# A change to a kernel

A Trainium2 kernel in Tile. Each change is traced through the code before it is run; then its result is given, and at the end why.

## The inputs

From the reference program:

~~~python
D_MODEL = 1024
BATCH = 1
SEQ = 128
DEPTH = 1
DEC_BATCH = 1
DEC_SEQ = 512
PAST_LEN = 128
GRID_W = 64
D_HYENA = 1024
N_HEADS = 16
HEAD_DIM = 64
D_ATTN = N_HEADS * HEAD_DIM
WIN_ROWS_MAX = 8
WIN_COLS = 16
FILTER_EMB = 33
FILTER_BANDS = (FILTER_EMB - 1) // 2
FILTER_HIDDEN = 64
DECAY_TARGET = 1e-2
FAST_DECAY_PCT = 0.3
SLOW_DECAY_PCT = 1.5
MIN_DECAY = math.log(DECAY_TARGET) / SLOW_DECAY_PCT
MAX_DECAY = math.log(DECAY_TARGET) / FAST_DECAY_PCT
DECAY_SHIFT = 0.05
LN_EPS = 1e-5
ALPHA = (2.0 * DEPTH) ** 0.25
BETA = (8.0 * DEPTH) ** -0.25
D_IN = 4 * D_HYENA + 4 * D_ATTN + 2 * D_MODEL
NEG_INF = -1e30
kernel_name = "hyena_natten_gated_deepnorm_step"
_drawn_inputs = setup_inputs
def setup_inputs(seed: int = 0) -> dict:
    key = jax.random.key(seed)
    ks = jax.random.split(key, 24)
    def nrm(k, shape, s):
        return jax.random.normal(k, shape, jnp.float32) * s
    return {
        "x_prompt": nrm(ks[0], (BATCH, SEQ, D_MODEL), 1.0),
        "x_sample": nrm(ks[1], (DEC_BATCH, DEC_SEQ, D_MODEL), 1.0),
        "c": nrm(ks[2], (DEC_BATCH, D_MODEL), 1.0),
        "cache_k": nrm(ks[3], (DEC_BATCH, DEPTH, PAST_LEN, N_HEADS, HEAD_DIM), 1.0),
        "cache_v": nrm(ks[4], (DEC_BATCH, DEPTH, PAST_LEN, N_HEADS, HEAD_DIM), 1.0),
        "c_ctx": nrm(ks[5], (D_MODEL,), 1.0),
        "w_ada": nrm(ks[6], (DEPTH, D_MODEL, 3 * D_MODEL), 0.5 * D_MODEL ** -0.5),
        "b_ada": nrm(ks[7], (DEPTH, 3 * D_MODEL), 0.02),
        "w_in": nrm(ks[8], (DEPTH, D_MODEL, D_IN), D_MODEL ** -0.5),
        "conv_w": nrm(ks[9], (DEPTH, 3, 3 * D_HYENA), 0.5),
        "conv_b": nrm(ks[10], (DEPTH, 3 * D_HYENA), 0.02),
        "filt_w1": nrm(ks[11], (DEPTH, FILTER_EMB, FILTER_HIDDEN), FILTER_EMB ** -0.5),
        "filt_b1": nrm(ks[12], (DEPTH, FILTER_HIDDEN), 0.1),
        "filt_w2": nrm(ks[13], (DEPTH, FILTER_HIDDEN, FILTER_HIDDEN), FILTER_HIDDEN ** -0.5),
        "filt_b2": nrm(ks[14], (DEPTH, FILTER_HIDDEN), 0.1),
        "filt_w3": nrm(ks[15], (DEPTH, FILTER_HIDDEN, 2 * D_HYENA), 0.1 * FILTER_HIDDEN ** -0.5),
        "filt_freq": 1.0 + nrm(ks[16], (DEPTH, 2, FILTER_HIDDEN), 0.1),
        "hyena_d": nrm(ks[17], (DEPTH, D_HYENA), 0.5),
        "rpb": nrm(ks[18], (DEPTH, N_HEADS, 2 * WIN_ROWS_MAX - 1, 2 * WIN_COLS - 1), 0.1),
        "w_bh": nrm(ks[19], (DEPTH, D_HYENA, D_MODEL), BETA * D_HYENA ** -0.5),
        "w_ba": nrm(ks[20], (DEPTH, D_ATTN, D_MODEL), BETA * D_ATTN ** -0.5),
        "w_out": nrm(ks[21], (DEPTH, D_MODEL, D_MODEL), BETA * D_MODEL ** -0.5),
        "ln_g": 1.0 + nrm(ks[22], (DEPTH, D_MODEL), 0.01),
        "ln_b": nrm(ks[23], (DEPTH, D_MODEL), 0.01),
    }
def setup_inputs(seed=0):
    import zlib
    import numpy as np
    out = dict(_drawn_inputs(seed))
    spreads = {}
    factors = {'c': 2.863,
     'cache_k': 8.0,
     'cache_v': 8.0,
     'conv_w': 3.017,
     'conv_b': 8.0,
     'filt_w1': 4.364,
     'filt_b1': 8.0,
     'filt_w2': 4.569,
     'filt_b2': 8.0,
     'filt_w3': 4.2,
     'filt_freq': 8.0,
     'hyena_d': 4.01,
     'rpb': 8.0,
     'w_bh': 3.058,
     'w_ba': 4.928,
     'w_out': 2.879,
     'ln_g': 5.65,
     'ln_b': 5.817}
    for name, (base, spread) in spreads.items():
        noise = np.random.default_rng([zlib.crc32(name.encode()), seed]).standard_normal(out[name].shape)
        drawn = base * np.exp(spread * noise) if base else spread * noise
        out[name] = __import__('jax').numpy.asarray(drawn.astype(out[name].dtype))
    for name, factor in factors.items():
        out[name] = (out[name] * factor).astype(out[name].dtype)
    return out
~~~

## The kernel

This version passes the check below. Parts that the changes do not touch are left out, as marked.

~~~python
import math
from contextlib import ExitStack
import numpy as np
import concourse.bass as bass
import concourse.tile as tile
from concourse import mybir
from concourse._compat import with_exitstack
F32 = mybir.dt.float32
F32R = mybir.dt.float32r
AF = mybir.ActivationFunctionType
ALU = mybir.AluOpType
PSUM = bass.MemoryType.PSUM
D = 1024
LP = 128
LS = 512
NK = 8
NT = 640
HALF = 320
PC = 0
SC = 128
ALPHA = 2.0 ** 0.25
LN_EPS = 1e-5
BIG = 1e30
T_Q, T_K, T_V, T_GA, T_MH, T_MA, T_BH, T_BA, T_WO = 32, 40, 48, 56, 64, 72, 80, 88, 96
KEYW = (24, 32, 32, 24)
TM_OFF = (0, 320, 704)
TM_LEN = 1024
@with_exitstack
def tile_hyena_natten_step(ctx: ExitStack, tc: tile.TileContext, a, o):
    nc = tc.nc
    P = 128
    def f(ap):
        return ap.bitcast(F32)
    def fr(ap):
        return ap.bitcast(F32R)
    def two(t):
        return t.rearrange("p (a b) -> p a b", a=2)
    pinned = [True]
    last = []
    def load_to(dst, src):
        ins = nc.sync.dma_start(dst, src)
        last[:] = [ins]
        if pinned[0]:
            tc.keep_in_program_order(ins)
    def weave(main, side, n_main, n_side):
        done, taken = 0, 0
        for _ in main:
            done += 1
            while taken * n_main < done * n_side:
                if next(side, StopIteration) is StopIteration:
                    break
                taken += 1
        for _ in side:
            pass
    left, right = ctx.enter_context(ExitStack()), ctx.enter_context(ExitStack())
    const = left.enter_context(tc.tile_pool(name="const", bufs=1))
    wp = left.enter_context(tc.tile_pool(name="wp", bufs=2))
    yhp = left.enter_context(tc.tile_pool(name="yhp", bufs=1))
    hp = right.enter_context(tc.tile_pool(name="hp", bufs=1, side="right"))
    ps_mm = ctx.enter_context(tc.tile_pool(name="ps_mm", bufs=2, space=PSUM))
    ps_ax = ctx.enter_context(tc.tile_pool(name="ps_ax", bufs=4, space=PSUM))
    def aux(name):
        return ps_ax.tile([P, 512], F32, tag="aux", name=name)
    def split(dst_h, dst_l, src, eng=None):
        hi = nc.scalar.activation(dst_h, src, AF.Copy)
        return hi, (eng or nc.vector).tensor_tensor(dst_l, src, f(dst_h), op=ALU.subtract)
    def load(name, shape):
        t = const.tile(shape, F32, tag=name, name=name)
        nc.scalar.dma_start(t[:], a[name])
        return t
    def row(pool, tag, name, dt=F32, bufs=NK + 1):
        return pool.tile([P, NT], dt, tag=tag, bufs=bufs, name=name)
    cc = const.tile([P, NK, 2], F32, tag="cc", name="cc")
    load_to(cc[:], a["cc"])
    hH = hp.tile([P, NK, NT], F32R, tag="hH", name="hH")
    hL = hp.tile([P, NK, NT], F32R, tag="hL", name="hL")
    st = const.tile([P, NK, 32], F32, tag="st", name="st")
    mod = const.tile([P, 2, NK, 2], F32, tag="mod", name="mod")
    early, raws, banks = {}, {}, {}
    def wraw(i):
        raws[i] = wp.tile([P, 1024], F32, tag="raw", name=f"raw{i}")
        load_to(raws[i][:], a["wall"][i])
    def wtile(i, eng=None, dst=None):
        if i in early:
            return early.pop(i)
        if i not in raws:
            wraw(i)
        if dst is None:
            wh = wp.tile([P, 1024], F32R, tag="wh", name=f"wh{i}")
            wl = wp.tile([P, 1024], F32R, tag="wl", name=f"wl{i}")
            dst = [wh[:]], [wl[:]]
        raw, n = raws.pop(i), 1024 // len(dst[0])
        for j, (wh, wl) in enumerate(zip(*dst)):
            split(wh, wl, raw[:, n * j : n * j + n], eng)
        return [[w[c // n][:, c % n : c % n + P] for c in range(0, 1024, P)] for w in dst]
    def mm3(out, lh, ll, rh, rl, start=True, stop=True):
        nc.tensor.matmul(out, lh, rh, start=start, stop=False, skip_group_check=True)
        nc.tensor.matmul(out, lh, rl, start=False, stop=False, skip_group_check=True)
        nc.tensor.matmul(out, ll, rh, start=False, stop=stop, skip_group_check=True)
    def bank(i, ps_pair=None):
        if ps_pair:
            return (*ps_pair, None)
        both = ps_mm.tile([P, 2, 512], F32, tag="mm", name=f"mm{i}")
        return both[:, 0], both[:, 1], both
    def accumulate(ps, w, k, xh, xl):
        for wt, x, first, last in ((w[0], xh, True, False), (w[0], xl, False, False), (w[1], xh, False, True)):
            for hf in range(2):
                nc.tensor.matmul(
                    ps[hf][:, :HALF], wt[k], x[:, hf * HALF : (hf + 1) * HALF],
                    start=(first and k == 0), stop=(last and k == NK - 1), skip_group_check=True,
                )
    def proj(i, xh=None, xl=None, eng=None):
        if i in banks:
            return banks.pop(i)
        w = wtile(i, eng)
        ps = bank(i)
        for k in range(NK):
            accumulate(ps, w, k, xh[k] if xh else hH[:, k], xl[k] if xl else hL[:, k])
        return ps
    out = {"yh": {}}
    hy = ctx.enter_context(ExitStack())
    hyc = hy.enter_context(tc.tile_pool(name="hyc", bufs=1, side="right"))
    hid = hyc.tile([P, 640], F32R, tag="hid", name="hid")
    hw = hy.enter_context(tc.tile_pool(name="hw", bufs=1, side="right"))
    hwa_stack = ctx.enter_context(ExitStack())
    hwa = hwa_stack.enter_context(tc.tile_pool(name="hwa", bufs=1))
    def temp(tag, name, bufs=1):
        return hw.tile([P, NT], F32, tag=tag, bufs=bufs, name=name)
    def hidden_loads():
        for name, shape in (("fs1", [64, 2]), ("fw2", [64, P]), ("fs2", [P, 2]), ("fw1", [33, 64])):
            out[name] = const.tile(shape, F32, tag=name, name=name)
            nc.scalar.dma_start(out[name][:], a[name])
        out["zemb"] = temp("u", "zemb", 4)[:33]
        nc.scalar.dma_start(out["zemb"], a["zemb"])
    C1 = 6.28125
    C2 = 0.0019350051879882812
    C3 = float(np.float32(2 * math.pi - C1 - C2))
    MAGIC = 12582912.0
    def sin_layer(n, fs, w, src, dst):
        ar = temp("e", f"arg{n}")[:n]
        kr = temp("plus", f"turns{n}")[:n]
        for hf in range(2):
            hs = slice(hf * 320, hf * 320 + 320)
            ps = aux(f"ps_f{n}{hf}")
            nc.tensor.matmul(ps[:n, :320], w[:], src[:, hs], start=True, stop=True)
            nc.vector.tensor_scalar(ar[:, hs], ps[:n, :320], fs[:n, 0:1], fs[:n, 1:2], op0=ALU.add, op1=ALU.mult)
        nc.vector.tensor_scalar(kr, ar, 1.0 / (2 * math.pi), MAGIC, op0=ALU.mult, op1=ALU.add)
        nc.vector.tensor_scalar_add(kr, kr, -MAGIC)
        for c in (C1, C2, C3):
            nc.vector.scalar_tensor_tensor(ar, kr, -c, ar, op0=ALU.mult, op1=ALU.add)
        nc.vector.tensor_scalar(ar, ar, 3.1415925, -3.1415925, op0=ALU.min, op1=ALU.max)
        nc.scalar.activation(dst, ar, AF.Sin)
    def hidden1():
        out["hf1"] = temp("u", "hf1", 4)[:64]
        sin_layer(64, out["fs1"], out["fw1"], out["zemb"], out["hf1"])
    def hidden2():
        hf2 = temp("minus", "hf2")[:]
        sin_layer(P, out["fs2"], out["fw2"], out["hf1"], hf2)
        nc.scalar.activation(hid[:], hf2, AF.Copy)
        nc.vector.tensor_tensor(hid[64:], hf2[64:], f(hid[64:]), op=ALU.subtract)
    th0 = const.tile([P, 2 * NK], F32, tag="th0", name="th0")
    ccf = cc[:].rearrange("p k c -> p (k c)")
    nc.scalar.activation(th0[:], ccf, AF.Tanh, scale=0.5)
    nc.vector.scalar_tensor_tensor(th0[:], th0[:], 1.0, ccf, op0=ALU.add, op1=ALU.mult)
    nc.gpsimd.memset(st[:], 0.0)
    nc.vector.tensor_scalar_mul(st[:, :, 0:2], th0[:].rearrange("p (k c) -> p k c", c=2), 0.5)
    def ada(ch, ps, raw):
        load_to(raw, a["wada"][ch])
        for t in range(2):
            for j in range(4):
                kt = 4 * t + j
                nc.tensor.matmul(
                    ps[32 * j : 32 * j + 32, :], st[:, kt, :], raw[:, P * kt : P * kt + P],
                    start=(t == 0), stop=(t == 1), skip_group_check=True, tile_position=(0, 32 * j),
                )
    def prologue():
        backlog = []
        def work(n):
            for i, k in backlog[:n]:
                accumulate(banks[i], early[i], k, hH[:, k], hL[:, k])
            del backlog[:n]
        def begin(i, dst=None, ps_pair=None):
            early[i] = wtile(i, dst=dst)
            banks[i] = bank(i, ps_pair)
        for n in ("bss", "sel"):
            out[n] = load(n, a[n].shape)
        nc.vector.tensor_scalar_add(out["bss"][:, 1], out["bss"][:, 1], 1.0)
        hidden_loads()
        for n in ("convw", "hyd", "ident"):
            out[n] = load(n, a[n].shape)
        WORK = ((0, 0, 0), (0, 1, 0), (1, 1, 1), (1, 2, 2), (1, 1, 1), (1, 1, 1), (1, 1, 1), (1, 1, 1))
        ready = []
        for k in range(NK):
            psa = aux(f"adaT{k}")
            wt = hw.tile([P, 2048], F32, tag="XWFXWFXW"[k], name=f"ada{k}")
            for part in range(2):
                ada(part * 8 + k, psa[:, part * P : part * P + P], wt[:, 1024 * part : 1024 * part + 1024])
                work(WORK[k][part])
            row_ = hwa.tile([P, 2 * P], F32, tag="fb", bufs=2, name=f"row{k}")
            nc.scalar.activation(row_[:], psa[:, : 2 * P], AF.Copy)
            xt = row(yhp, "yh", f"xt{k}")
            load_to(xt[:], a["xT"][:, k])
            if k == 0:
                begin(0)
            if k == 1:
                begin(8)
            if k == 2:
                w1 = [row(yhp, "yh", f"w1_{i}", F32R)[:, :512] for i in range(4)]
                begin(1, (w1[:2], w1[2:]), (aux("mm1lo"), aux("mm1hi")))
            if k == 7:
                w9 = hw.tile([P, 2, 1024], F32R, tag="X", name="w9")
                early[9] = wtile(9, dst=([w9[:, 0]], [w9[:, 1]]))
            work(WORK[k][2])
            psm = aux(f"modT{k}")
            for c in range(2):
                nc.tensor.matmul(
                    psm[:, c * 2 : c * 2 + 2], row_[:, c * P : c * P + P], out["sel"][:, 0:2],
                    start=True, stop=True, skip_group_check=True,
                )
            nc.vector.tensor_tensor(
                mod[:, :, k, :], psm[:, 0:4].rearrange("p (s c) -> p s c", s=2),
                out["bss"][:, :, k : k + 1].to_broadcast([P, 2, 2]), op=ALU.add,
            )
            hx = hwa.tile([P, NT], F32, tag="cv", bufs=2, name=f"hx{k}")
            for c, s0, n in ((0, PC, LP), (1, SC, LS)):
                nc.vector.tensor_scalar(
                    hx[:, s0 : s0 + n], xt[:, s0 : s0 + n], mod[:, 1, k, c : c + 1], mod[:, 0, k, c : c + 1],
                    op0=ALU.mult, op1=ALU.add,
                )
            split(hH[:, k], hL[:, k], hx[:], nc.vector if k % 2 else nc.gpsimd)
            if k == 1:
                hidden1()
            if k == 5:
                hidden2()
            ready.append(k)
            backlog += [(i, j) for i, k0 in ((0, 0), (8, 1), (1, 2)) for j in ready if k >= k0 and (j == k or k == k0)]
        load_filter(0)
        dft_consts()
        work(len(backlog))
    dftH = hyc.tile([P, 2, 5, 2, P], F32R, tag="dftH", name="dftH")
    dftL = hyc.tile([P, 2, 5, 2, P], F32R, tag="dftL", name="dftL")
    ndH = hyc.tile([P, 2, P], F32R, tag="ndH", name="ndH")
    ndL = hyc.tile([P, 2, P], F32R, tag="ndL", name="ndL")
    def dft_consts():
        raw = hw.tile([P, 2560], F32, tag="F", name="draw")
        for i in range(2):
            load_to(raw[:, i * 1280 : i * 1280 + 1280], a["dft"][:, i * 1280 : i * 1280 + 1280])
        for i in range(4):
            cs = slice(i * 640, i * 640 + 640)
            for ins in split(dftH[:].rearrange("p a b c d -> p (a b c d)")[:, cs], dftL[:].rearrange("p a b c d -> p (a b c d)")[:, cs], raw[:, cs], nc.gpsimd):
                tc.keep_in_program_order(ins)
        for nd, src in ((ndH, dftH), (ndL, dftL)):
            nc.scalar.activation(nd[:], f(src[:, 0, 3]), AF.Copy, scale=-1.0)
    def dft_pair(ps, cls, c_src, s_src):
        for i, (sh, sl) in enumerate((c_src, s_src)):
            mm3(ps[i], dftH[:, 0, cls, i, :], dftL[:, 0, cls, i, :], sh, sl)
    pre = {}
    def load_decay(q, cls):
        pre[q, cls] = hwa.tile([P, 256], F32, tag="dec", bufs=2, name=f"dec{q}_{cls}")
        load_to(pre[q, cls][:], a["decay"][:, q, cls])
    def load_filter(q):
        pre[q] = hwa.tile([P, 512], F32, tag="sd", bufs=2, name=f"w3_{q}")
        load_to(pre[q][:], a["fw3"][:, q])
        load_decay(q, 0)
        load_decay(q, 2)
    def filter_spectrum(q):
        if q not in pre:
            load_filter(q)
        w3 = pre[q]
        w3h = hwa.tile([P, 512], F32R, tag="w3h", name=f"w3h_{q}")
        w3l = hwa.tile([P, 512], F32R, tag="w3l", name=f"w3l_{q}")
        split(w3h[:], w3l[:], w3[:])
        def src(cls):
            ps = aux(f"fl{q}_{cls}")
            hs = hid[:, cls * P : cls * P + P]
            nc.tensor.matmul(ps[:], hs, w3h[:], start=True, stop=False)
            nc.tensor.matmul(ps[:], hs, w3l[:], start=False, stop=True)
            if (q, cls) not in pre:
                load_decay(q, cls)
            dec = pre[q, cls]
            fb = hwa.tile([P, 2, 256], F32, tag="fb", bufs=2, name=f"fb{q}_{cls}")
            nc.vector.tensor_tensor(fb[:], two(ps[:]), dec[:].unsqueeze(1).to_broadcast([P, 2, 256]), op=ALU.mult)
            if cls in (0, 4):
                nc.gpsimd.memset(fb[0:1, 1, :], 0.0)
            sd = hwa.tile([P, 2, 256], F32, tag="sd", bufs=2, name=f"sd{q}_{cls}")
            nc.gpsimd.tensor_tensor(sd[:, 0], fb[:, 0], fb[:, 1], op=ALU.add)
            nc.gpsimd.tensor_tensor(sd[:, 1], fb[:, 0], fb[:, 1], op=ALU.subtract)
            sh = hw.tile([P, 2, 256], F32R, tag="shl", bufs=4, name=f"sh{q}_{cls}")
            sl = hw.tile([P, 2, 256], F32R, tag="shl", bufs=4, name=f"sl{q}_{cls}")
            split(sh[:], sl[:], sd[:])
            return (sh[:, 0], sl[:, 0]), (sh[:, 1], sl[:, 1])
        s0 = src(0)
        yield
        x = hw.tile([P, 10, 256], F32, tag="F", name=f"F{q}")
        out[f"F{q}"] = x
        pa = aux(f"fa{q}")
        dft_pair((pa[:, 0:256], pa[:, 256:512]), 0, *s0)
        nc.scalar.activation(x[:, 0:6:5], two(pa[:]), AF.Copy)
        yield
        s2 = src(2)
        yield
        pb = aux(f"fb{q}")
        dft_pair((pb[:, 0:256], pb[:, 256:512]), 2, *s2)
        nc.vector.tensor_tensor(x[:, 1:7:5], x[:, 0:6:5], two(pb[:]), op=ALU.add)
        nc.vector.tensor_tensor(x[:, 3:8:4], x[:, 0:6:5], two(pb[:]), op=ALU.subtract)
        yield
        pc = pd = None
        for cls in (1, 3):
            cs, ds = src(cls)
            yield
            first = cls == 1
            if first:
                pc = aux(f"fc{q}")
                pd = aux(f"fd{q}")
            for dst, i, (sh, sl), neg, lead in (
                (pc[:, :256], 0, cs, False, True), (pc[:, 256:], 1, ds, False, False),
                (pd[:, :256], 1, cs, not first, True), (pd[:, 256:], 0, ds, not first, False),
            ):
                lh, ll = (ndH[:, i], ndL[:, i]) if neg else (dftH[:, 0, cls, i], dftL[:, 0, cls, i])
                mm3(dst, lh, ll, sh, sl, start=first and lead, stop=not first)
            yield
        nc.vector.tensor_tensor(x[:, 0:6:5], x[:, 1:7:5], two(pc[:]), op=ALU.add)
        nc.vector.tensor_tensor(x[:, 1:7:5], x[:, 1:7:5], two(pc[:]), op=ALU.subtract)
        nc.vector.tensor_tensor(x[:, 2:9:6], x[:, 3:8:4], two(pd[:]), op=ALU.add)
        nc.vector.tensor_tensor(x[:, 3:8:4], x[:, 3:8:4], two(pd[:]), op=ALU.subtract)
        yield
        s4 = src(4)
        yield
        pp = aux(f"fp{q}")
        dft_pair((pp[:, 0:256], pp[:, 256:512]), 4, *s4)
        nc.scalar.activation(x[:, 4:10:5], two(pp[:]), AF.Copy)
        yield
    N_FILTER = 11
    zss = []
    for i in range(2):
        zs = hwa.tile([P, 644], F32, tag=f"zs{i}", name=f"zs{i}")
        nc.gpsimd.memset(zs[:, 0:1], 0.0)
        nc.gpsimd.memset(zs[:, 129:130], 0.0)
        nc.gpsimd.memset(zs[:, 642:643], 0.0)
        zss.append(zs)
    def conv_tile(i, dst):
        lo, hi, both = proj(i, eng=nc.gpsimd)
        convw = out["convw"]
        zs = zss[0]
        zss.reverse()
        nc.scalar.activation(zs[:, 1:129], lo[:, :LP], AF.Copy)
        nc.scalar.activation(zs[:, 130:322], lo[:, LP:HALF], AF.Copy)
        nc.scalar.activation(zs[:, 322:642], hi[:, :HALF], AF.Copy)
        parts = ((two(dst), both[:, :, :HALF]),) if both else ((dst[:, :HALF], lo[:, :HALF]), (dst[:, HALF:], hi[:, :HALF]))
        for d, z in parts:
            nc.scalar.activation(d, z, AF.Identity, scale=convw[:, i, 1:2], bias=convw[:, i, 3:4])
        for c0, z0, n in ((PC, 0, LP), (SC, 129, LS)):
            for c, sh in ((0, 0), (2, 2)):
                d = dst[:, c0 : c0 + n]
                nc.vector.scalar_tensor_tensor(
                    d, zs[:, z0 + sh : z0 + sh + n], convw[:, i, c : c + 1], d, op0=ALU.mult, op1=ALU.add
                )
    def gate_tile(i, dst, eng=None):
        ps = proj(i, eng=eng)[2]
        nc.scalar.activation(two(dst), ps[:, :, :HALF], AF.Tanh, scale=0.5)
        nc.vector.scalar_tensor_tensor(two(dst), two(dst), 1.0, ps[:, :, :HALF], op0=ALU.add, op1=ALU.mult)
    def quarter_head(q):
        us = []
        out[f"u{q}"] = us
        for i in range(2):
            n = 2 * q + i
            u = hw.tile([P, NT], F32, tag="u", bufs=4, name=f"u{n}")
            x1 = hwa.tile([P, NT], F32, tag="cv", bufs=2, name=f"x1_{n}")
            conv_tile(n, u[:])
            yield
            conv_tile(8 + n, x1[:])
            nc.gpsimd.tensor_tensor(u[:], u[:], x1[:], op=ALU.mult)
            us.append(u)
            yield
    half_done = set()
    def gate_conv(n):
        if n in half_done:
            yh = out["yh"][n]
            nc.gpsimd.tensor_tensor(yh[:], yh[:], out[f"u{n // 2}"][n % 2][:], op=ALU.mult)
        half_done.add(n)
    def quarter_tail(q):
        yh = out["yh"]
        for i in range(2):
            n = 2 * q + i
            x0 = hwa.tile([P, NT], F32, tag="cv", bufs=2, name=f"x0_{n}")
            conv_tile(16 + n, x0[:])
            yield
            yh[n] = row(yhp, "yh", f"yh{n}")
            gate_tile(24 + n, yh[n][:], nc.gpsimd)
            nc.gpsimd.tensor_tensor(yh[n][:], yh[n][:], x0[:], op=ALU.mult)
            gate_conv(n)
            yield
    def long_conv(q):
        us, F, ident = out[f"u{q}"], out[f"F{q}"], out["ident"]
        def src(cls):
            ps = aux(f"ut{q}_{cls}")
            for i in range(2):
                s = us[i][:, SC + cls : SC + LS : 4] if cls < 4 else us[i][:, PC : PC + LP]
                nc.tensor.transpose(ps[:, i * P : i * P + P], s, ident[:])
            uh = hw.tile([P, 256], F32R, tag="uhl", bufs=4, name=f"uh{q}_{cls}")
            ul = hw.tile([P, 256], F32R, tag="uhl", bufs=4, name=f"ul{q}_{cls}")
            split(uh[:], ul[:], ps[:, :256])
            return (uh[:], ul[:]), (uh[:], ul[:])
        X = hw.tile([P, 10, 256], F32, tag="X", name=f"X{q}")
        e = hw.tile([P, 4, 256], F32, tag="e", name=f"e_X{q}")
        plus = hw.tile([P, 4, 256], F32, tag="plus", name=f"pl_X{q}")
        minus = hw.tile([P, 4, 256], F32, tag="minus", name=f"mi_X{q}")
        for g in range(2):
            srcs = [src(2 * g), src(2 * g + 1)]
            yield
            pc = aux(f"c{g}_X{q}")
            psn = aux(f"s{g}_X{q}")
            for i in range(2):
                dft_pair((pc[:, 256 * i : 256 * i + 256], psn[:, 256 * i : 256 * i + 256]), 2 * g + i, *srcs[i])
            if g == 0:
                nc.scalar.activation(e[:, 0:2], two(pc[:]), AF.Copy)
                nc.scalar.activation(e[:, 2:4], two(psn[:]), AF.Copy)
            else:
                nc.vector.tensor_tensor(plus[:, 0:2], e[:, 0:2], two(pc[:]), op=ALU.add)
                nc.vector.tensor_tensor(minus[:, 0:4:3], e[:, 0:2], two(pc[:]), op=ALU.subtract)
                nc.vector.tensor_tensor(plus[:, 2:4], e[:, 2:4], two(psn[:]), op=ALU.add)
                nc.vector.tensor_tensor(minus[:, 1:3], e[:, 2:4], two(psn[:]), op=ALU.subtract)
            yield
        s4 = src(4)
        pp = aux(f"p_X{q}")
        dft_pair((pp[:, 0:256], pp[:, 256:512]), 4, *s4)
        nc.scalar.activation(X[:, 4:10:5], two(pp[:]), AF.Copy)
        nc.vector.tensor_tensor(X[:, 0:6:5], plus[:, 0:4:2], plus[:, 1:4:2], op=ALU.add)
        nc.vector.tensor_tensor(X[:, 1:7:5], plus[:, 0:4:2], plus[:, 1:4:2], op=ALU.subtract)
        yield
        nc.vector.tensor_tensor(X[:, 2:9:6], minus[:, 0:2], minus[:, 2:4], op=ALU.add)
        nc.vector.tensor_tensor(X[:, 3:8:4], minus[:, 0:2], minus[:, 2:4], op=ALU.subtract)
        yield
        W = hw.tile([P, 10, 256], F32, tag="W", name=f"W{q}")
        nc.vector.tensor_tensor(W[:, 0:5], X[:, 0:5], F[:, 5:10], op=ALU.mult)
        nc.gpsimd.tensor_tensor(W[:, 5:10], X[:, 5:10], F[:, 0:5], op=ALU.mult)
        yield
        nc.vector.tensor_tensor(X[:], X[:], F[:], op=ALU.mult)
        yield
        R = out[f"R{q}"] = X
        out[f"W{q}"] = W
# ... lines 442 to 444 left out
    def long_conv_back(q):
        us, ident, hyd, R, W = out[f"u{q}"], out["ident"], out["hyd"], out[f"R{q}"], out[f"W{q}"]
        ab = hw.tile([P, 4, 256], F32, tag="plus", name=f"ab{q}")
        gd = hw.tile([P, 4, 256], F32, tag="minus", name=f"gd{q}")
# ... lines 449 to 462 left out
        ye = hw.tile([P, 4, 256], F32, tag="e", name=f"ye{q}")
        yp = hw.tile([P, 256], F32, tag="minus", name=f"yep{q}")
        for g, rs_ in enumerate(((0, 2), (1, 3), (4,))):
            pb = aux(f"yb{q}_{g}")
            dst = ye[:, 2 * g : 2 * g + 2] if g < 2 else yp[:]
            for i, r in enumerate(rs_):
                s = pq[:, r : r + 6 : 5] if r < 4 else R[:, 4:10:5]
                ph = hw.tile([P, 2, 256], F32R, tag="shl", bufs=4, name=f"ph{q}_{r}")
                pl = hw.tile([P, 2, 256], F32R, tag="shl", bufs=4, name=f"pl{q}_{r}")
# ... lines 472 to 498 left out
    N_CONV, N_BACK = 10, 9
    def braid(x, y):
        gens = [x, y]
        while gens:
            for g in list(gens):
                if next(g, StopIteration) is StopIteration:
                    gens.remove(g)
                else:
                    yield
    def chain(*gens):
        for g in gens:
            yield from g
# ... lines 511 to 519 left out
    def rows(h):
        return slice(64 * h, 64 * h + 64)
    KP = slice(768, 896)
    def blocked(ps, name, keys=False):
        t = out["slots_l"].tile([P, 896 if keys else 640], F32, tag="blk", bufs=2, name=name)
        if keys:
            ck = a["ck"][int(name[2:])]
            load_to(t[:, 0:P], ck)
            load_to(t[:, 640:768], ck)
        nc.scalar.activation(t[:, KP] if keys else t[:, :LP], ps[:, 0, PC : PC + LP], AF.Copy)
        dst = t[:, P : P + LS].rearrange("p (b r c) -> p r b c", b=8, r=8)
        nc.scalar.activation(dst[:, 0:3], ps[:, 0, SC:HALF].rearrange("p (r b c) -> p r b c", r=3, b=8), AF.Copy)
        nc.scalar.activation(dst[:, 3:8], ps[:, 1, :320].rearrange("p (r b c) -> p r b c", r=5, b=8), AF.Copy)
        return t
    def blk(b, n):
        return slice(LP + 64 * b, LP + 64 * (b + n))
    SLOT = dict(q0=NT, q1=NT, kh0=896, kh1=896, kl0=896, kl1=896, v=768)
    def slot(j, tag, dt, name):
        pool = out["slots_l"] if j % 2 == 0 else out["slots_r"]
        return pool.tile([P, SLOT[tag]], dt, tag=tag, name=name)
    def qkv_pair(j):
# ... lines 541 to 543 left out
        for h in range(2):
# ... lines 545 to 549 left out
            )
            q.append(t)
        yield
        kb = blocked(proj(T_K + j)[2], f"kb{j}", True)
        nc.sync.dma_start(o["new_kT"][j], kb[:, KP])
        for h in range(2):
# ... lines 556 to 560 left out
            for d in range(2):
                nc.vector.tensor_tensor(tl[rows(d)], src, f(th[rows(h)]), op=ALU.subtract)
            kk.append((th, tl))
        yield
        vb = blocked(proj(T_V + j)[2], f"vb{j}")
# ... lines 566 to 577 left out
    def hand_over():
        yield from quarter_tail(3)
        hwa_stack.close()
        out["slots_l"] = left.enter_context(tc.tile_pool(name="slots_l", bufs=1))
        yield from qkv_pair(0)
# ... lines 583 to 585 left out
    yap = tail.enter_context(tc.tile_pool(name="yap", bufs=1, side="right"))
    ya = [row(yap, "ya", f"ya{j}") for j in range(NK)]
    ac = ctx.enter_context(ExitStack())
    at = ac.enter_context(tc.tile_pool(name="at", bufs=1, side="right"))
    out["slots_r"] = at
    mask = at.tile([P, 640], F32, tag="mask", name="mask")
    load_to(mask[:], a["mask"])
    tms = []
    for i in range(2):
        tm = at.tile([P, TM_LEN], F32, tag=f"tm{i}", name=f"tm{i}")
        for c in (0, 576, 896):
            nc.gpsimd.memset(tm[:, c : c + P], 0.0)
        tms.append(tm)
    def bias_tile(hd):
        tb = at.tile([P, 256], F32, tag="tb", bufs=2, name=f"tb{hd}")
        load_to(tb[:], a["rpbT"][hd])
        tm = tms[hd % 2]
        for off, m0, n, t0 in ((TM_OFF[0] + P, 0, 192, 64), (TM_OFF[1], 192, 256, 0), (TM_OFF[2], 448, 192, 0)):
            nc.gpsimd.tensor_tensor(tm[:, off : off + n], mask[:, m0 : m0 + n], tb[:, t0 : t0 + n], op=ALU.subtract)
        return tm
    CHUNKS = (
        ((0, P, 192), (4, 64, 128), (None, P, 0)),
# ... lines 608 to 611 left out
    SPANS = (
# ... lines 613 to 617 left out
    def probs(q, kk, tm, b, name):
# ... lines 619 to 627 left out
        p = at.tile([P, 384], F32, tag="p", bufs=6, name=f"p{name}")
        sm = at.tile([P, 3], F32, tag="sm", bufs=8, name=f"sm{name}")
# ... lines 630 to 634 left out
        nc.gpsimd.tensor_scalar_mul(p[:, :n], p[:, :n], sm[:, 2:3])
        return p
    def transposed(p, b, name):
        pt = aux(f"pt{name}")
        for i, (g, k, c0) in enumerate(CHUNKS[b]):
            nc.tensor.transpose(pt[:, i * P : i * P + P], p[:, c0 : c0 + P], ident[:])
        ptS = at.tile([P, 384], F32, tag="pts", bufs=4, name=f"pts{name}")
        nc.scalar.activation(ptS[:], pt[:, :384], AF.Copy)
        return ptS
    def pvm(dst, lhs, rhs, start, stop):
        nc.tensor.matmul(dst, lhs, rhs, start=start, stop=stop, skip_group_check=True)
    def attend(j):
        q, kk = out[f"qkv{j}"]
        v = out[f"v{j}"]
        cv = at.tile([P, P], F32, tag="cacheV", bufs=2, name=f"cv{j}")
        load_to(cv[:], a["cv"][:, j * P : j * P + P])
        tm = [bias_tile(2 * j + h) for h in range(2)]
        ops = None
        def finish(b, ps):
            nonlocal ops
            if ops is None:
                ops = aux(f"o{j}")
            pts = [transposed(ps[h], b, f"{j}_{h}_{b}") for h in range(2)]
            for i, (g, k, _) in enumerate(CHUNKS[b]):
                for h in range(2):
                    lhs = cv[:, rows(h)] if g is None else v[:k, g * P + 64 * h : g * P + 64 * h + 64]
                    pvm(ops[rows(h), b * P : b * P + P], lhs, pts[h][:k, i * P : i * P + P], i == 0, i == 2)
# ... lines 662 to 666 left out
        p = at.tile([P, 2, P], F32, tag="p", bufs=6, name=f"pp{j}")
        sm = at.tile([P, 3, 2], F32, tag="smp", bufs=2, name=f"smp{j}")
# ... lines 669 to 683 left out
        ptS = at.tile([P, 2 * P], F32, tag="pts", bufs=4, name=f"ptsp{j}")
# ... lines 685 to 702 left out
    N_ATT = 11
    def gate_a(j):
        out[f"sg{j}"] = sg = at.tile([P, NT], F32, tag="sg", bufs=2, name=f"sg{j}") if j else row(yhp, "yh", "sg0")
        gate_tile(T_GA + j, sg[:])
        yield
    def mix_h():
        for n, tag in enumerate(("q0", "q1", "kh0", "kh1", "kl0", "kl1", "v", "blk")):
            ps = proj(T_MH + n)[2]
            if tag == "blk":
                th = out["slots_l"].tile([P, NT], F32, tag="blk", bufs=2, name="m7")
            else:
                th = slot(0, tag, F32, f"mh{n}")
            nc.scalar.activation(two(th[:, :NT]), ps[:, :, :HALF], AF.Tanh, scale=0.5)
            out[f"mh{n}"] = th
            yield
# ... lines 718 to 725 left out
    mp = tail.enter_context(tc.tile_pool(name="mp", bufs=1, side="right"))
    lp = left.enter_context(tc.tile_pool(name="lp", bufs=1))
    gpart = lp.tile([P, D], F32, tag="gpart", name="gpart")
    yhH = [row(lp, "yhH", f"yhH{n}", F32R, NK) for n in range(NK)]
    yhL = []
    for n in range(NK):
        yhL.append(row(yhp, "yh", f"yhL{n}", F32R))
        split(yhH[n][:], yhL[n][:], yh[n][:], nc.gpsimd if n % 3 == 2 else None)
    yaH = [row(mp, "yaH", f"yaH{n}", F32R, NK) for n in range(NK)]
    yaL = []
    def gate_rows():
        for pair in range(2):
            ps = aux(f"gate{pair}")
            for i in range(4):
                raw = wp.tile([P, D], F32, tag="raw", name=f"gate{pair}{i}")
                ada(16 + 4 * pair + i, ps[:, i * P : i * P + P], raw[:])
                yield
            nc.scalar.activation(gpart[:, pair * 512 : pair * 512 + 512], ps[:], AF.Copy)
    side = gate_rows()
    for n in range(NK):
        th = out[f"mh{n}"][:, :NT]
        ps = proj(T_BH + n, yhH, yhL)[2]
        nc.vector.scalar_tensor_tensor(two(th), two(th), 1.0, ps[:, :, :HALF], op0=ALU.add, op1=ALU.mult)
        yaL.append(row(yap, "ya", f"yaL{n}", F32R))
        split(yaH[n][:], yaL[n][:], ya[n][:], nc.gpsimd)
        next(side, None)
    mH, mL = yhH, yhL
    gbc = lp.tile([P, 2, D], F32, tag="gbc", name="gbc")
    eps = lp.tile([P, 1], F32, tag="eps", name="eps")
    nc.gpsimd.memset(eps[:], LN_EPS)
    def gate_bias():
        selr = lp.tile([P, 2], F32R, tag="selr", name="selr")
        nc.scalar.activation(selr[:], sel[:], AF.Copy, scale=0.25)
        b0 = wp.tile([P, D], F32, tag="raw", name="b0")
        load_to(b0[:], a["rows"][0:1].to_broadcast([P, D]))
        gt = out["slots_l"].tile([P, 2, 384], F32R, tag="blk", bufs=2, name="gt")
        for c0, n in ((0, 384), (384, 384), (768, 256)):
# ... lines 763 to 770 left out
    def mix_a(n):
        ps = proj(T_MA + n)[2]
        th = mp.tile([P, NT], F32, tag="th", bufs=2, name=f"mta{n}")
        nc.scalar.activation(two(th[:]), ps[:, :, :HALF], AF.Tanh, scale=0.5)
        return th
    nxt = mix_a(0)
    for n in range(NK):
# ... lines 778 to 786 left out
    woh = lp.tile([P, D], F32R, tag="woh", name="woh")
    wol = lp.tile([P, D], F32R, tag="wol", name="wol")
    wohH = hp.tile([P, 5, D], F32R, tag="hH", name="wohH")
    wolH = hp.tile([P, 5, D], F32R, tag="hL", name="wolH")
    for k in range(NK):
        raw = wp.tile([P, D], F32, tag="raw", name=f"wo{k}")
        load_to(raw[:], a["wall"][T_WO + k])
        if k == 0:
            wo.append((woh[:], wol[:]))
        elif k < 6:
            wo.append((wohH[:, k - 1], wolH[:, k - 1]))
        else:
            wh = wp.tile([P, D], F32R, tag="wh", name=f"woh{k}")
            wl = wp.tile([P, D], F32R, tag="wl", name=f"wol{k}")
            wo.append((wh[:], wl[:]))
        split(*wo[k], raw[:])
    tail.close()
    fin = ctx.enter_context(tc.tile_pool(name="fin", bufs=1, side="right"))
    bc = fin.tile([P, 2, D], F32, tag="bc", name="bc")
    def out_tile(t, split_cols):
# ... lines 807 to 810 left out
        else:
            ps = ps_mm.tile([P, 2, 512], F32, tag="mm", name=f"out{t}")
            parts = [[(ps[:, hf], hf * 512, 512) for hf in range(2)]]
        for part in parts:
            for k in range(NK):
                wh, wl = wo[k]
                for m, w, first, last in ((mH, wh, True, False), (mH, wl, False, False), (mL, wh, False, True)):
                    for dst, c, n in part:
                        ins = nc.tensor.matmul(
                            dst, m[k][:, c0 : c0 + P], w[:, c : c + n],
                            start=(first and k == 0), stop=(last and k == NK - 1), skip_group_check=True,
                        )
                        if split_cols and first and k == 0:
                            tc.keep_in_program_order(ins)
        return [x for part in parts for x in part]
    def norm_tile(t, ps, last):
        x = fin.tile([P, D], F32, tag="x", bufs=2, name=f"x{t}")
        load_to(x[:], a["xB"][t])
        r = fin.tile([P, D], F32, tag="r", bufs=2, name=f"r{t}")
        st6 = fin.tile([P, 3, 6], F32, tag="st6", bufs=2, name=f"st6_{t}")
# ... lines 831 to 836 left out
        mv = fin.tile([P, 5], F32, tag="mv", bufs=2, name=f"mv{t}")
# ... lines 838 to 857 left out
    for i in range(2):
        load_to(bc[:, i], a["rows"][i + 1 : i + 2].to_broadcast([P, D]))
    for t in range(5):
        ps = out_tile(t, ((0, 512), (512, 256), (768, 256)) if t == 4 else ())
        norm_tile(t, ps, t == 4)
def _host_constants():
    f32 = np.float32
    zs, decs = [], []
    for L in (LS, LP):
# ... lines 867 to 876 left out
        else:
            zs.append(z)
            decs.append(dec)
    zemb = np.ascontiguousarray(np.concatenate(zs, 0).T)
    decay = np.stack(decs).reshape(5, 128, 4, 256).transpose(1, 2, 0, 3)
    k = np.arange(128) + 0.5
# ... lines 883 to 898 left out
    for m0, w, lo in ((0, 24, np.maximum(qc - 8, 0)), (192, 32, qc), (448, 24, 8 + np.minimum(qc - 8, 0))):
# ... lines 900 to 902 left out
        mask[:, m0 : m0 + 8 * w][ok] = 0.0
    c = dict(zemb=zemb, decay=decay, dft=dft.reshape(128, -1), sel=sel, mask=mask, ident=np.eye(128))
    return {n: np.ascontiguousarray(v, dtype=f32) for n, v in c.items()}
def _linspace(start, stop, n):
    f32 = np.float32
    step = np.arange(n - 1, dtype=f32) / f32(n - 1)
    out = f32(start) * (f32(1) - step) + f32(stop) * step
    return np.concatenate([out, [f32(stop)]]).astype(f32)
def _layout(inp):
    g = {n: np.asarray(v) for n, v in inp.items()}
    x = np.concatenate([g["x_prompt"][0], g["x_sample"][0]], axis=0)
    def ktiles(w):
        n = w.shape[1] // 128
        return w.reshape(8, 128, n, 128).transpose(2, 1, 0, 3).reshape(n, 128, 1024)
    w_in = g["w_in"][0]
    wall = np.concatenate(
# ... lines 919 to 922 left out
    fr = g["filt_freq"][0]
    fs2 = np.stack([b2, fr[1]], axis=1)
    w2 = g["filt_w2"][0]
    convw = np.concatenate([g["conv_w"][0], g["conv_b"]], axis=0).reshape(4, 24, 128).transpose(2, 1, 0)
# ... lines 927 to 931 left out
    out = dict(
        xT=x.T.reshape(8, 128, 640).transpose(1, 0, 2), xB=x.reshape(5, 128, 1024),
        cc=np.stack([g["c_ctx"], g["c"][0]], axis=1).reshape(8, 128, 2).transpose(1, 0, 2),
        wada=ktiles(g["w_ada"][0]), bss=b_ada[:2048].reshape(2, 8, 128).transpose(2, 0, 1),
        rows=np.stack([b_ada[2048:], g["ln_g"][0], g["ln_b"][0]]),
        wall=wall, convw=convw, hyd=g["hyena_d"][0].reshape(8, 128).T,
        fw1=g["filt_w1"][0], fw2=np.concatenate([w2, w2], axis=1), fw3=np.concatenate([w3, w3], axis=0),
        fs1=np.stack([b1, fr[0]], axis=1), fs2=np.concatenate([fs2, fs2], axis=0),
        rpbT=rpbT, ck=ck, cv=g["cache_v"][0, 0].reshape(128, 1024),
    )
    return {n: np.ascontiguousarray(v) for n, v in out.items()}
_OUTS = dict(y=(5, 128, 1024), new_kT=(8, 128, 128), new_v=(128, 1024))
def kernel(**inputs):
# ... lines 945 to 948 left out
    a = {n: nc.dram_tensor(n, v.shape, mybir.dt.from_np(v.dtype), kind="ExternalInput").ap() for n, v in arrays.items()}
    o = {n: nc.dram_tensor(n, s, F32, kind="ExternalOutput").ap() for n, s in _OUTS.items()}
# ... lines 951 to 954 left out
    new_k = np.ascontiguousarray(r["new_kT"].reshape(1024, 128).T).reshape(1, 1, 128, 16, 64)
    return (
        np.ascontiguousarray(y[:128]).reshape(1, 128, 1024), np.ascontiguousarray(y[128:]).reshape(1, 512, 1024),
        new_k, r["new_v"].reshape(1, 1, 128, 16, 64),
    )
~~~

## The check

Each version is built for the chip and then run in the instruction-level simulator with its race detector on. The run must end, and the outputs must be finite and agree with the reference within bounds. A version can fail by a data race, a semaphore race, a deadlock, NaN or inf, wrong values, a read of memory that it has not written, or a refusal by the build. The simulator fills memory that was never written with NaN and refuses most reads of bytes that still belong to an earlier tile. Tile gives a tile its slot at its first write; tiles of one tag take their slots in the order in which the code first writes them, while other ready work may be reordered; a deadlock over slots is found when the kernel is built.

## Change 1, to the kernel above

~~~diff
--- before.py
+++ after.py
@@ -64,10 +64,10 @@
     def split(dst_h, dst_l, src, eng=None):
         hi = nc.scalar.activation(dst_h, src, AF.Copy)
         return hi, (eng or nc.vector).tensor_tensor(dst_l, src, f(dst_h), op=ALU.subtract)
+    smalls = []
     def load(name, shape):
-        t = const.tile(shape, F32, tag=name, name=name)
-        nc.scalar.dma_start(t[:], a[name])
-        return t
+        out[name] = const.tile(shape, F32, tag=name, name=name)
+        smalls.append((out[name][:], a[name]))
     def row(pool, tag, name, dt=F32, bufs=NK + 1):
         return pool.tile([P, NT], dt, tag=tag, bufs=bufs, name=name)
     cc = const.tile([P, NK, 2], F32, tag="cc", name="cc")
@@ -127,11 +127,10 @@
     def temp(tag, name, bufs=1):
         return hw.tile([P, NT], F32, tag=tag, bufs=bufs, name=name)
     def hidden_loads():
-        for name, shape in (("fs1", [64, 2]), ("fw2", [64, P]), ("fs2", [P, 2]), ("fw1", [33, 64])):
-            out[name] = const.tile(shape, F32, tag=name, name=name)
-            nc.scalar.dma_start(out[name][:], a[name])
         out["zemb"] = temp("u", "zemb", 4)[:33]
-        nc.scalar.dma_start(out["zemb"], a["zemb"])
+        smalls.append((out["zemb"], a["zemb"]))
+        for name, shape in (("fw1", [33, 64]), ("fs1", [64, 2]), ("fw2", [64, P]), ("fs2", [P, 2])):
+            load(name, shape)
     C1 = 6.28125
     C2 = 0.0019350051879882812
     C3 = float(np.float32(2 * math.pi - C1 - C2))
@@ -166,6 +165,8 @@
     nc.vector.tensor_scalar_mul(st[:, :, 0:2], th0[:].rearrange("p (k c) -> p k c", c=2), 0.5)
     def ada(ch, ps, raw):
         load_to(raw, a["wada"][ch])
+        if smalls:
+            load_to(*smalls.pop(0))
         for t in range(2):
             for j in range(4):
                 kt = 4 * t + j
@@ -183,13 +184,12 @@
             early[i] = wtile(i, dst=dst)
             banks[i] = bank(i, ps_pair)
         for n in ("bss", "sel"):
-            out[n] = load(n, a[n].shape)
-        nc.vector.tensor_scalar_add(out["bss"][:, 1], out["bss"][:, 1], 1.0)
+            load(n, a[n].shape)
         hidden_loads()
         for n in ("convw", "hyd", "ident"):
-            out[n] = load(n, a[n].shape)
-        WORK = ((0, 0, 0), (0, 1, 0), (1, 1, 1), (1, 2, 2), (1, 1, 1), (1, 1, 1), (1, 1, 1), (1, 1, 1))
-        ready = []
+            load(n, a[n].shape)
+        WORK = ((0, 0, 0), (0, 0, 0), (0, 1, 0), (1, 1, 1), (1, 2, 2), (1, 1, 1), (1, 1, 1), (1, 1, 1))
+        ready, late = [], []
         for k in range(NK):
             psa = aux(f"adaT{k}")
             wt = hw.tile([P, 2048], F32, tag="XWFXWFXW"[k], name=f"ada{k}")
@@ -198,6 +198,8 @@
                 work(WORK[k][part])
             row_ = hwa.tile([P, 2 * P], F32, tag="fb", bufs=2, name=f"row{k}")
             nc.scalar.activation(row_[:], psa[:, : 2 * P], AF.Copy)
+            if k == 0:
+                nc.vector.tensor_scalar_add(out["bss"][:, 1], out["bss"][:, 1], 1.0)
             xt = row(yhp, "yh", f"xt{k}")
             load_to(xt[:], a["xT"][:, k])
             if k == 0:
@@ -228,14 +230,17 @@
                     op0=ALU.mult, op1=ALU.add,
                 )
             split(hH[:, k], hL[:, k], hx[:], nc.vector if k % 2 else nc.gpsimd)
-            if k == 1:
+            if k == 2:
                 hidden1()
             if k == 5:
                 hidden2()
             ready.append(k)
-            backlog += [(i, j) for i, k0 in ((0, 0), (8, 1), (1, 2)) for j in ready if k >= k0 and (j == k or k == k0)]
+            arrive = [(i, j) for i, k0 in ((0, 0), (8, 1), (1, 2)) for j in ready if k >= k0 and (j == k or k == k0)]
+            backlog += late
+            late = arrive
         load_filter(0)
         dft_consts()
+        backlog += late
         work(len(backlog))
     dftH = hyc.tile([P, 2, 5, 2, P], F32R, tag="dftH", name="dftH")
     dftL = hyc.tile([P, 2, 5, 2, P], F32R, tag="dftL", name="dftL")
~~~

### Trace

1. The diff, hunk by hunk.
 - `load`: no DMA is issued. It stores the const tile in `out[name]` and appends a (dst, src) pair to `smalls`; it returns nothing.
 - `hidden_loads`: `zemb` (tag "u") and fw1, fs1, fw2, fs2 are queued in that order.
 - `ada`: after the raw load, one `smalls` entry goes out through `load_to`, on the sync queue and pinned.
 - `prologue` start: bss, sel, convw, hyd, ident are queued, the bss add is removed there, `WORK` is shifted and `late` is added.
 - Trip k=0: the bss add moves behind the two `ada` calls.
 - Loop end: `hidden1` moves from k=1 to k=2, and arrivals enter `backlog` one trip late. After the loop `backlog += late` precedes the final `work`.

2. Names. `load` refers to `out`, which is bound by `out = {"yh": {}}` after the definition but before `prologue` is defined, so the closure finds it when called. The printed callers of `load` are two loops in `prologue` and one in `hidden_loads`, and none uses a return value. `late` and `arrive` are locals of `prologue`. `backlog += late` extends the same list that `work` mutates with `del backlog[:n]`, so no second list appears.

3. Which trip loads each constant? `smalls` fills as bss, sel, zemb, fw1, fs1, fw2, fs2, convw, hyd, ident: ten entries. `ada` runs twice per trip and pops one each time.
 - k=0: bss, sel.
 - k=1: zemb, fw1.
 - k=2: fs1, fw2.
 - k=3: fs2, convw.
 - k=4: hyd, ident.
 - k=5 to 7: the list is empty, and `if smalls:` skips. The later `ada` calls in `gate_rows` also find it empty.

4. Is any constant read in the trace before its DMA is traced? Tile derives its dependencies from that order, so such a read would see unwritten bytes.
 - bss: the DMA is in the first `ada` of k=0. The add `out["bss"][:, 1] + 1.0` follows both `ada` calls, and the `mod` add reads bss after that in the same trip. The add still runs once.
 - sel: the DMA is in the second `ada` of k=0; the first read is the `modT0` matmul, later in that trip.
 - `hidden1` at k=2 reads fs1, fw1 and zemb, at pops five, four and three; the last of these leaves in `ada(2, ...)`, part 0. The call stands at the end of trip 2. At the old place, k=1, fs1 would have been missing, and the move is what covers it.
 - `hidden2` at k=5 reads fs2 (k=3), fw2 (k=2) and hf1 (k=2).
 - convw, hyd and ident are read in `conv_tile`, `long_conv` and `long_conv_back`, not inside `prologue`. The line that calls `prologue` is left out, but those readers already needed `out["convw"]` and the others to exist.
 Every printed read follows its write.

5. Are the DMAs legal? Destinations are SBUF const tiles or `zemb`'s first 33 partitions, sources are DRAM, F32 to F32, with no cast. The Trainium skill's DMA page places DMAs from both SP and ACT on HWDGE and orders them only by the completion semaphore. Moving queue therefore gives no implicit order and loses none that mattered: Tile makes a wait for each reader, including the read-modify-write of bss.

6. Can a pinned small load block the sync queue behind a slot? Const tags have one tile each, so their slot is free at once. zemb takes the first of four "u" slots; hf1 takes the second at k=2. No small load waits for a release. The neighbours on the queue are raw weight loads, whose slots are freed by `ada` matmuls, which need only `st`. xt5 needs a "yh" slot: xt0 to xt4 plus four w1 tiles fill nine, so it waits for hx0. hx0 needs `mod` from bss and sel, and both were issued in trip 0, ahead of xt5. No cycle.

7. The backlog by hand. Arrivals are:
 - k=0: (0,0).
 - k=1: (0,1), (8,0), (8,1).
 - k=2: (0,2), (8,2), (1,0), (1,1), (1,2).
 - k=3 to 7: three each.
 That is 1+3+5+15 = 24, three weights times eight k tiles. An arrival of trip k becomes usable in trip k+2.
 - k=0 and 1: `WORK` is zero and the list is empty.
 - k=2: one, (0,0), in part 1.
 - k=3: three, one at a time.
 - k=4: 1+2+2 = 5.
 - k=5, 6, 7: three each, for arrivals 3, 4, 5.
 - After the loop: arrivals 6 and 7, six pairs, by `work(len(backlog))`.
 1+3+5+9+6 = 24, so nothing is lost or repeated.

8. Is the accumulation order kept? Start is set at k==0 and stop at k==7. For weight 8 the pairs run 0, 1, 2 to 7; weight 1 starts (1,0), (1,1), (1,2). The list is FIFO and `late` is appended whole, so k==0 comes first and k==7 last in every bank. `banks[8]` begins at k=1 with first use at k=3; `banks[1]` begins at k=2 with first use at k=4. Each hH and hL slice was split two trips earlier. The Trainium skill's PSUM page says `first_mm` clears the bits of a whole bank on the 32-partition quadrants that the matmul writes; each of these groups has its own bank, so the interleaved `adaT` starts cannot clear them.

9. Do the four aux slots still suffice with `hidden1` at k=2? mm1lo and mm1hi are named at k=2 but first written by (1,0), now in trip 4 part 1. At k=2 only adaT2, modT2, ps_f640 and ps_f641 pass, and each is freed by its own reader. At k=4, adaT4 holds one, mm1lo and mm1hi two, leaving one for modT4; adaT4 is then freed by the `row_` copy. From there two slots cycle, enough for adaT, modT and the ps_f128 pair in `hidden2` at k=5, since each is read before another must wait on it. ps_mm has two slots, held by weights 0 and 8.

10. Other buffers held longer. wh and wl hold weights 0 and 8 until the final `work`, as their k=7 products always required; weight 9 goes to tag "X" instead. raw slots are freed by splits, not by accumulation. Tags "e" and "plus" take `hidden1` and then `hidden2` in order, and "minus" is untouched before `hidden2`. No tile grows, so the space total is unchanged.

11. Weighing. No definite or possible fault remains in the printed lines. The riskiest new access is `hidden1` reading `out["fs1"]`, loaded as the fifth entry; the `load_to(*smalls.pop(0))` in the first `ada` of trip 2 precedes it because of `if k == 2:`. The delayed backlog is closed by the last `backlog += late`. Left-out lines that might call `load` for its return value are the residual risk. The forecast is a pass.

Verdict before the run: it passes the check (chance of passing: 92 in 100).

### Result

The version passed the check.

## Why change 1 passed

A near version read memory that it had not written, or went out of bounds:

~~~text
RuntimeError: Attempt to read data for sbuf tensor zemb_114 (id: 25) accessed memory that's uninitialized
~~~

From that version to this one:

~~~diff
--- before.py
+++ after.py
@@ -128,8 +128,8 @@
         return hw.tile([P, NT], F32, tag=tag, bufs=bufs, name=name)
     def hidden_loads():
+        out["zemb"] = temp("u", "zemb", 4)[:33]
+        smalls.append((out["zemb"], a["zemb"]))
         for name, shape in (("fw1", [33, 64]), ("fs1", [64, 2]), ("fw2", [64, P]), ("fs2", [P, 2])):
             load(name, shape)
-        out["zemb"] = temp("u", "zemb", 4)[:33]
-        smalls.append((out["zemb"], a["zemb"]))
     C1 = 6.28125
     C2 = 0.0019350051879882812
@@ -231,5 +231,5 @@
                 )
             split(hH[:, k], hL[:, k], hx[:], nc.vector if k % 2 else nc.gpsimd)
-            if k == 1:
+            if k == 2:
                 hidden1()
             if k == 5:
~~~

`load` now only queues a DMA, and each `ada` call issues one until the queue is empty, two per trip. Tile orders a read only after writes traced before it, so `hidden1` must be traced after its three inputs are popped. That was the easiest place to break.

In the near version the queue ran bss, sel, fw1, fs1, fw2, fs2, zemb. `zemb` was the seventh pop, in the first `ada` of k=3, while `if k == 1:` called `hidden1` after four pops. The matmul on `src[:, hs]` then read `zemb` with no DMA traced before it. The message names that tensor, `zemb_114`.

This version needs both edits. `hidden_loads` queues zemb first, so the order is zemb third, fw1 fourth, fs1 fifth, and `if k == 2:` calls `hidden1` after six pops. With the reorder alone, k=1 would follow four pops and fs1 would be missing (not run). With the move alone, zemb would still be seventh after six pops (not run).

The rule that a read must follow its DMA in traced order is confirmed by the message; the counts come from the code. In the kernel before the change, `hidden_loads` issued the DMA at once, ahead of the loop, which is what protected `hidden1`.

On a chip. No chip run of this version is shown, and a pass in the simulator leaves that open.

The trace in hindsight. Step 4 decided it, with step 3's pop count: fs1 is pop five and leaves in the first `ada` of trip 2, before `hidden1`. Recounted: ten entries, 24 pairs, 1+3+5+9+6 used; these hold.

Step 8 is false where it says "Each hH and hL slice was split two trips earlier". Slice 0 is split in trip 0, but (8,0) is used in trip 3 and (1,0) in trip 4; slice 7 is split in trip 7 itself, and its pairs run after the loop. The order still holds, since every split is traced before its use.

Step 6 is false where it says that the `ada` matmuls "need only `st`". Each also needs its own raw load and an aux slot, and that slot may be freed by a reader that needs bss or fs1; the weight tiles of tag "raw" are freed by splits instead, as step 10 says. The conclusion of no cycle holds, since the loads that those readers need stand earlier on the queue.

Steps 4 and 11 lean on left-out lines, the call of `prologue` and any further caller of `load`; the pass settles that doubt for the checker.

To carry over. When loads are moved from one early block into a queue drained a fixed number per loop trip, count each consumer's pop position against the trip where it is called. Check the queue order and the call's trip together, since either alone may leave an input unwritten.
